# A change to a kernel

A Trainium2 kernel in raw Bass. Each change is traced through the code before it is run; then its result is given, and at the end why.

## The inputs

From the reference program:

~~~python
D_MODEL = 1024
BATCH = 1
SEQ = 512
DEPTH = 2
DEC_BATCH = 8
DEC_SEQ = 1
PAST_LEN = 4096
PAGE_SIZE = 128
A_HEADS = 8
A_NOPE = 64
A_ROPE = 32
A_V = 64
A_Q_LORA = 384
A_KV_LORA = 256
ROPE_BASE = 10000.0
ATT_BLOCK = 128
SM_SCALE = (A_NOPE + A_ROPE) ** -0.5
B_HEADS = 4
B_DK = 128
B_DV = 128
B_CHUNK = 16
C_WIDTH = D_MODEL
C_KERNEL = 3
D_FF = ((8 * D_MODEL // 3 + 127) // 128) * 128
RMS_EPS = 1e-6
N_AB_LAYERS = (DEPTH + 1) // 2
N_C_LAYERS = DEPTH // 2
AB_SPLITS = (A_Q_LORA, A_KV_LORA, A_ROPE, B_HEADS * B_DK, B_HEADS * B_DK, B_HEADS * B_DV, B_HEADS * B_DV)
AB_IN = A_Q_LORA + A_KV_LORA + A_ROPE + 2 * B_HEADS * B_DK + 2 * B_HEADS * B_DV
AB_MIX = A_HEADS * A_V + B_HEADS * B_DV
kernel_name = 'hybrid_mla_hgrn2_shortconv_macaron_step'
_drawn_inputs = setup_inputs
def setup_inputs(seed: int = 0) -> dict:
    key = jax.random.key(seed)
    ks = jax.random.split(key, 24)
    f32 = jnp.float32
    n_pages = PAST_LEN // PAGE_SIZE
    n_pool = (DEC_BATCH * n_pages * 5) // 4
    def w(k, shape, fan_in):
        return jax.random.normal(k, shape, f32) * (fan_in ** -0.5)
    def gain(k, shape):
        return 1.0 + 0.05 * jax.random.normal(k, shape, f32)
    page_table = jax.random.permutation(ks[6], n_pool)[:DEC_BATCH * n_pages].reshape(DEC_BATCH, n_pages).astype(jnp.int32)
    return {
        'x_prompt': jax.random.normal(ks[0], (BATCH, SEQ, D_MODEL), f32),
        'x_sample': jax.random.normal(ks[1], (DEC_BATCH, DEC_SEQ, D_MODEL), f32),
        'cache_ckv': jax.random.normal(ks[2], (N_AB_LAYERS, n_pool, PAGE_SIZE, A_KV_LORA), f32),
        'cache_kpe': jax.random.normal(ks[3], (N_AB_LAYERS, n_pool, PAGE_SIZE, A_ROPE), f32),
        'state_hgrn': 0.5 * jax.random.normal(ks[4], (N_AB_LAYERS, DEC_BATCH, B_HEADS, B_DK, B_DV), f32),
        'state_conv': jax.random.normal(ks[5], (N_C_LAYERS, DEC_BATCH, C_KERNEL - 1, C_WIDTH), f32),
        'page_table': page_table,
        'norm_g': gain(ks[7], (DEPTH, 3, D_MODEL)),
        'final_norm_g': gain(ks[8], (D_MODEL,)),
        'w_ffn_gate': w(ks[9], (DEPTH, 2, D_MODEL, D_FF), D_MODEL),
        'w_ffn_up': w(ks[10], (DEPTH, 2, D_MODEL, D_FF), D_MODEL),
        'w_ffn_down': w(ks[11], (DEPTH, 2, D_FF, D_MODEL), D_FF),
        'w_in_ab': w(ks[12], (N_AB_LAYERS, D_MODEL, AB_IN), D_MODEL),
        'g_q_lora': gain(ks[13], (N_AB_LAYERS, A_Q_LORA)),
        'g_kv_lora': gain(ks[14], (N_AB_LAYERS, A_KV_LORA)),
        'w_uq': w(ks[15], (N_AB_LAYERS, A_Q_LORA, A_HEADS * (A_NOPE + A_ROPE)), A_Q_LORA),
        'w_ukv': w(ks[16], (N_AB_LAYERS, A_KV_LORA, A_HEADS * (A_NOPE + A_V)), A_KV_LORA),
        'hgrn_lower_bound': 0.1 * jax.random.normal(ks[17], (DEPTH + 1, B_HEADS * B_DK), f32),
        'g_hgrn_out': gain(ks[18], (N_AB_LAYERS, B_DV)),
        'w_out_ab': w(ks[19], (N_AB_LAYERS, AB_MIX, D_MODEL), AB_MIX),
        'w_in_c': w(ks[20], (N_C_LAYERS, D_MODEL, 3 * C_WIDTH), D_MODEL),
        'w_conv_c': w(ks[21], (N_C_LAYERS, C_KERNEL, C_WIDTH), C_KERNEL),
        'w_out_c': w(ks[22], (N_C_LAYERS, C_WIDTH, D_MODEL), C_WIDTH),
    }
def setup_inputs(seed=0):
    import zlib
    import numpy as np
    out = dict(_drawn_inputs(seed))
    spreads = {}
    factors = {'cache_ckv': 2.826, 'cache_kpe': 5.191, 'g_q_lora': 8.0}
    for name, (base, spread) in spreads.items():
        noise = np.random.default_rng([zlib.crc32(name.encode()), seed]).standard_normal(out[name].shape)
        drawn = base * np.exp(spread * noise) if base else spread * noise
        out[name] = jnp.asarray(drawn.astype(out[name].dtype))
    for name, factor in factors.items():
        out[name] = (out[name] * factor).astype(out[name].dtype)
    return out
~~~

## The kernel

This version passes the check below. Parts that the changes do not touch are left out, as marked.

~~~python
from contextlib import ExitStack
import numpy as np
import concourse.bass as bass
from concourse import mybir
from concourse.alu_op_type import AluOpType as ALU
F32 = mybir.dt.float32
F32R = mybir.dt.float32r
I32 = mybir.dt.int32
ACT = mybir.ActivationFunctionType
AX = mybir.AxisListType
P = 128
D_MODEL, SEQ, BATCH_D, D_FF = 1024, 512, 8, 2816
NT = SEQ + BATCH_D
# ... lines 14 to 16 left out
HEADS, NOPE, ROPE, VDIM, Q_LORA, KV_LORA = 8, 64, 32, 64, 384, 256
QC, CC = Q_LORA // P, KV_LORA // P
BH, DK = 4, 128
CHUNK = 16
PAGE, PAGES, POOL = 128, 32, 320
SM_SCALE = (NOPE + ROPE) ** -0.5
EPS = 1e-6
NEG = -1e30
# ... lines 25 to 40 left out
    U0[_name], G0[_name] = _u, _g
    _u, _g = _u + _units, _g + _groups
# ... lines 43 to 64 stand in the diff
    with ctx:
        sems = {}
        def S(name):
            if name not in sems:
                sems[name] = ctx.enter_context(nc.semaphore(name))
            return sems[name]
# ... lines 71 to 77 left out
        TOK = NT * 4
# ... lines 79 to 82 left out
        at_t = top[0]
        t1, t2, t3, acc = [tile(n, [P, NT]) for n in ("t1", "t2", "t3", "acc")]
        r = tile("r", [P, NT])
        cst = tile("cst", [P, C_W])
# ... lines 87 to 89 left out
        at_kpe = top[0]
        k_pe = tile("k_pe", [P, NT])
        rope_r = tile("rope_r", [P, NT])
        lb = tile("lb", [P, 4, BH])
        at_h = top[0]
        h_hi = tile("h_hi", [P, KC, NT], F32R)
        h_lo = tile("h_lo", [P, KC, NT], F32R)
        at_a = top[0]
        a_hi = tile("a_hi", [P, FC, NT], F32R)
        a_lo = tile("a_lo", [P, FC, NT], F32R)
        at_e = top[0]
        def tiles_at(start, *specs):
            out = []
            for name, shape, *dt in specs:
                out.append(tile(name, shape, dt[0] if dt else F32, offset=start))
                start += (int(np.prod(shape[1:])) * 4 + 31) // 32 * 32
            assert start <= nc.sbuf_usable_end, (name, start, nc.sbuf_usable_end)
# ... lines 107 to 114 stand in the diff
                                               ("v_t", [P, BLOCKS, HEADS * VDIM]), ("prob", [P, 10, P]), ("prob_t", [P, 10, P]))
        cq_hi, cq_lo, ckv_hi, ckv_lo, squares = tiles_at(
            at_h, ("cq_hi", [P, QC, NT], F32R), ("cq_lo", [P, QC, NT], F32R), ("ckv_hi", [P, CC, NT], F32R),
            ("ckv_lo", [P, CC, NT], F32R), ("squares", [P, 4, NT]))
        st0, st1, v_diag0 = tiles_at(at_h + 10 * TOK, *[(n, [P, BH, P]) for n in ("st0", "st1", "v_diag0")])
# ... lines 120 to 163 stand in the diff
        def split_hi(n0, step=None):
            n = n0 if step is None else n0 + step
            slot = n0 % 3
            nc.scalar.wait_ge(S(f"w_loaded{slot}"), 16 * (n0 // 3 + 1) + (0 if step is None else step.loads))
# ... lines 168 to 182 left out
        def multiply(slot, g, hi, lo, k0, chunks, first, last, wait_chunk=None):
# ... lines 184 to 218 left out
        def chunk_act(res, d, dd, split=True):
# ... lines 220 to 231 left out
        def chunk_dve(res, d, dd, split=True):
# ... lines 233 to 259 left out
        def over(eng, peel, total, per, body, tail=0):
# ... lines 261 to 274 left out
        def tri(b):
            return b * (b + 1) // 2
# ... lines 277 to 311 stand in the diff
                skip_runtime_bounds_check_because="DVE has clamped the entries to the pool")
            return [values[JOB * e:JOB * (e + 1)] for e in range(jobs)]
        @block.sync
        def _(sp):
# ... lines 316 to 329 left out
            sp.dma_start(pages[:], dram["pages"]).then_inc(S("pages_loaded"), 16)
            n_cache = -(-(U0["ab_out"] + 3) // 3) * 3
            stream(3, n_cache)
            sp.wait_ge(S("pages_ready"), 1)
# ... lines 334 to 340 stand in the diff
                    if k % 4 == 0:
# ... lines 342 to 349 stand in the diff
                sp.wait_ge(S("y_ready"), n + 1)
                sp.dma_start(dram["y"][:, n], x[:, n, :]).then_inc(S("y_stored"), 16)
            sp.wait_ge(S("y_stored"), 16 * KC)
        @block.gpsimd
        def _(pool):
# ... lines 355 to 379 left out
            for b in range(BATCH_D):
                pool.wait_ge(S("s_new"), b + 1)
# ... lines 382 to 399 stand in the diff
            pool.dma_start(dram["conv_s"][:, :, 1, :], c_last[:]).then_inc(S("conv_s_stored"), 16)
# ... lines 401 to 405 left out
        def _(act):
# ... lines 407 to 483 left out
            def hgrn():
                def keep(m):
                    act.wait_ge(S("att_mm"), m + 1)
                    if m >= 3:
                        act.wait_ge(S("o_mm"), m - 2)
                    act.activation(kdv[m % 3][:].rearrange("p a d -> p (a d)"), bank[m % 2][:, 0:2 * P], ACT.Copy).then_inc(S("kv_kept"), 1)
# ... lines 490 to 512 left out
                for h in range(BH):
                    for hf in range(2):
                        act.wait_ge(S("o_summed"), 2 * h + hf + 1)
                        act.activation(o_fac[:, h, half[hf]], bank[4 + (2 * h + hf) % 4][:, 0:HALF], ACT.Ln,
                                       bias=cst[:, C_EPS:C_EPS + 1], scale=1.0 / DK).then_inc(S("o_log"), 1)
# ... lines 518 to 530 left out
            def qkv():
                n0 = U0["uq"]
                for h in range(HEADS):
                    for hf in range(2):
# ... lines 535 to 538 left out
                        act.activation(t2[NOPE:NOPE + ROPE, half[hf]], t1[NOPE + ROPE:P, half[hf]], ACT.Copy).then_inc(S("q_moved"), 1)
# ... lines 540 to 562 stand in the diff
                        act.wait_ge(S("max_scaled"), i + 1)
                        if b == 0 and i:
                            act.wait_ge(S("p_transposed"), 3 * i)
                        act.activation(prob[:, tri(b):tri(b + 1), :].rearrange("p a k -> p (a k)"), score_at[b], ACT.Exp,
                                       bias=mx_p[:, 1, b:b + 1], scale=SM_SCALE, accum_out=sum_p[:, 0, b:b + 1]) \
                            .then_inc(S("p_exp"), 1)
                    if 14 <= t < 17:
# ... lines 570 to 574 left out
                        act.activation(prob_t[:, 4 * e:4 * e + size, :].rearrange("p a k -> p (a k)"),
                                       bank[5 + e][:, 0:size * P], ACT.Copy).then_inc(S("pt_kept"), 1)
                    if t == 25:
# ... lines 578 to 619 stand in the diff
                    act.activation(m_hi[rows, i // 2, SEQ:NT], bank[0][rows, i * BATCH_D:(i + 1) * BATCH_D], ACT.Copy) \
# ... lines 621 to 665 left out
        def _(dve):
# ... lines 667 to 774 left out
            def hgrn():
# ... lines 776 to 845 left out
                for b in range(BATCH_D):
# ... lines 847 to 851 left out
                    for h in range(BH):
                        last = dve.scalar_tensor_tensor(s_b[:, h, :], bank[4 + b % 2][:, h * P:(h + 1) * P], k_all[:, h, SEQ + b:SEQ + b + 1],
# ... lines 854 to 874 left out
            def qkv():
# ... lines 876 to 884 left out
                for h in range(HEADS):
# ... lines 886 to 898 left out
                    if h in (2, 5, 7):
# ... lines 900 to 925 stand in the diff
                        dve.wait_ge(S("s_mm"), BLOCKS * i + max(b, 1) + 1)
                        s = score_at[b]
                        dve.tensor_tensor(s[:, b * P:(b + 1) * P], s[:, b * P:(b + 1) * P], causal, ALU.add).then_inc(S("s_masked"), 1)
# ... lines 929 to 942 left out
                    if t == 25:
                        rows = slice(i % 2 * VDIM, (i % 2 + 1) * VDIM)
                        dve.wait_ge(S("oa_hi_done"), i + 1)
                        dve.tensor_tensor(m_lo[rows, i // 2, 0:SEQ], bank[4][rows, :], m_hi[rows, i // 2, 0:SEQ], ALU.subtract) \
# ... lines 947 to 1010 stand in the diff
                    dve.wait_ge(S("oa_hi_done"), 2 * HEADS)
                    dve.tensor_tensor(m_lo[rows, i // 2, SEQ:NT], bank[0][rows, i * BATCH_D:(i + 1) * BATCH_D],
                                      m_hi[rows, i // 2, SEQ:NT], ALU.subtract).then_inc(S("oa_lo_done"), 1)
# ... lines 1014 to 1109 left out
        def _(pe):
# ... lines 1111 to 1185 left out
                def scores(m):
                    h, b = divmod(m, BLOCKS)
                    if m >= 2:
                        pe.wait_ge(S("kv_kept"), m - 1)
                        pe.wait_ge(S("att_masked"), m - 1)
                    nc.tensor.transpose(bank[m % 2][:, 0:P], kd[:, h, o_block(h, b)], ident)
                    nc.tensor.transpose(bank[m % 2][:, P:2 * P], z[:, Z_I + h, o_block(h, b)], ident)
                    mm(bank[m % 2][:, 2 * P:3 * P], ke[:, h, o_block(h, b)], qe[:, h, o_block(h, b)], start=True, stop=True) \
                        .then_inc(S("att_mm"), 1)
# ... lines 1195 to 1301 left out
            def attention():
# ... lines 1303 to 1311 left out
                def own_queries():
                    for c in range(CC):
                        for h in range(HEADS):
                            last = mm(bank[2][:, c * HB + h * BATCH_D:c * HB + (h + 1) * BATCH_D], w_uk[:, h, c * P:(c + 1) * P],
                                      q_t[0:NOPE, h, SEQ:NT], start=True, stop=True)
                    last.then_inc(S("q_lat_mm"), 1)
                def own_scores():
                    pe.wait_ge(S("q_own_ready"), 1)
                    for b in range(BATCH_D):
# ... lines 1321 to 1366 stand in the diff
                        if i:
                            pe.wait_ge(S("pt_kept"), 3 * (i - 1) + max(b, 1))
# ... lines 1369 to 1375 left out
                    if 20 <= t < 20 + BLOCKS:
# ... lines 1377 to 1384 left out
                        if b == BLOCKS - 1:
# ... lines 1386 to 1436 stand in the diff
                    pr_heads = slice(i // 2 * 2, i // 2 * 2 + 2)
# ... lines 1438 to 1470 left out
    both = np.stack([gate, up], axis=1).reshape(-1, P, UNIT)
# ... lines 1472 to 1477 left out
def lay_out(i):
    w_in = i["w_in_ab"][0]
    cuts = np.cumsum([Q_LORA, KV_LORA, ROPE, BH * DK, BH * DK, BH * DK])
    c_q, c_kv, k_pe, q_b, f_b, i_b, g_b = np.split(w_in, cuts, axis=1)
# ... lines 1482 to 1501 left out
    cst = np.zeros((P, C_W), np.float32)
# ... lines 1503 to 1505 left out
    inv = np.power(np.float32(10000.0), -np.arange(0, ROPE, 2, dtype=np.float32) / np.float32(ROPE)).astype(np.float32)
# ... lines 1507 to 1511 left out
    cst[:, C_CAUSAL:C_CAUSAL + P] = np.where(t[None, :] <= t[:, None], 0.0, NEG)
# ... lines 1513 to 1519 stand in the diff
    both = np.concatenate([lat, i["cache_kpe"][0]], axis=2).reshape(POOL, PAGE, SK, SR).transpose(0, 3, 2, 1)
# ... lines 1521 to 1529 left out
OUTS = {"y": (P, KC, NT), "ckv": (P, CC, NT), "k_pe": (ROPE, NT), "state_p": (P, BH, P), "state_s": (BATCH_D, P, BH, P),
        "conv_p": (P, KC, 2), "conv_s": (P, KC, 2, BATCH_D)}
def kernel(**inputs):
# ... lines 1533 to 1542 left out
    y, ckv, k_pe, state_p, state_s, conv_p, conv_s = (got[f"out_{k}"] for k in OUTS)
    y = y.transpose(2, 1, 0).reshape(NT, D_MODEL)
    ckv = ckv.transpose(2, 1, 0).reshape(NT, KV_LORA)
    k_pe = k_pe.T
# ... lines 1547 to 1551 left out
~~~

## The check

Each version is built for the chip and then run in the instruction-level simulator with its race detector on. The run must end, and the outputs must be finite and agree with the reference within bounds. A version can fail by a data race, a semaphore race, a deadlock, NaN or inf, wrong values, a read of memory that it has not written, or a refusal by the build. The simulator fills memory that was never written with NaN and refuses most reads of bytes that still belong to an earlier tile.

## Change 1, to the kernel above

~~~diff
--- before.py
+++ after.py
@@ -43,22 +43,22 @@
 N_UNITS = _u
 BLOCKS = SEQ // P
 CH_BLK = P // CHUNK
-GRP = 4
-N_GRP = PAGES // GRP
-G_ROWS = N_GRP * HEADS
 JOB = 2
 SK = 3
 SR = (KV_LORA + ROPE) // SK
 S_W = SK * P
-S_RING, V_RING, HI_RING = 6, 6, 5
+RING = 8
+COLG = 4
+CG = P // COLG
 JOBS_SEQ = PAGES // JOB
+QUADS = JOBS_SEQ // COLG
 S_JOBS = BATCH_D * JOBS_SEQ
-LAG = JOBS_SEQ + 10
-WINDOW = 3 * (G_ROWS - HEADS) + 2 * HEADS
+S_COLS = PAGES // COLG * PAGE
+LAG = JOBS_SEQ + 8
 assert N_UNITS % 3 == 0
 READS = {"ffn0": 0, "ab": 1, "ffn1": 2, "ffn2": 3, "c": 4, "ffn3": 5}
 FFN_NO = {"ffn0": 0, "ffn1": 1, "ffn2": 2, "ffn3": 3}
-C_IDENT, C_ONES, C_ROPE, C_CAUSAL, C_INTRA, C_CHUNK, C_EPS, C_SEL, C_W = 0, 128, 256, 776, 904, 1032, 1040, 1041, 1057
+C_IDENT, C_ONES, C_ROPE, C_CAUSAL, C_INTRA, C_CHUNK, C_EPS, C_SEL, C_W = 0, 128, 256, 776, 904, 1032, 1040, 1041, 1169
 G_NORM, G_FINAL, G_Q, G_KV, G_LB, G_OUT, G_CONV, G_W = 0, 48, 56, 59, 61, 73, 74, 98
 def build(nc, dram):
     ctx = ExitStack()
@@ -107,8 +107,8 @@
             return out
         m_hi, m_lo = tiles_at(at_a + 28 * TOK, ("m_hi", [P, KC, NT], F32R), ("m_lo", [P, KC, NT], F32R))
         z, = tiles_at(at_a, ("z", [P, AB_UNITS, NT]))
-        k_all, bcum, qe, ke, kd = tiles_at(at_a + 22 * TOK, ("k_all", [P, BH, NT]), ("bcum", [P, BH, SEQ]),
-                                           ("qe", [P, BH, SEQ]), ("ke", [P, BH, SEQ]), ("kd", [P, BH, SEQ]))
+        k_all, bcum, qe, ke, kd, decay = tiles_at(at_a + 22 * TOK, ("k_all", [P, BH, NT]), ("bcum", [P, BH, SEQ]),
+                                           ("qe", [P, BH, SEQ]), ("ke", [P, BH, SEQ]), ("kd", [P, BH, SEQ]), ("decay", [P, BH, SEQ // CHUNK]))
         v_blk = tiles_at(at_a + 26 * TOK, ("v_blk0", [P, CH_BLK, P]), ("v_blk1", [P, CH_BLK, P]))
         o_fac, = tiles_at(at_a + 26 * TOK, ("o_fac", [P, BH, NT]))
         q_t, k_t, v_t, prob, prob_t = tiles_at(at_a, ("q_t", [P, HEADS, NT]), ("k_t", [P, HEADS, SEQ]),
@@ -120,44 +120,36 @@
         st2, st3, v_diag1 = tiles_at(at_e, *[(n, [P, BH, P]) for n in ("st2", "st3", "v_diag1")])
         st, v_diag = [st0, st1, st2, st3], [v_diag0, v_diag1]
         ckv, = tiles_at(at_h + 14 * TOK, ("ckv", [P, CC, NT]))
-        rings = tiles_at(at_h, *[(f"s_raw{i}", [P, JOB, S_W]) for i in range(S_RING)],
-                         *[(f"v_raw{i}", [P, JOB, KV_LORA]) for i in range(V_RING)],
-                         ("o_sb", [P, CC * P]), ("mx_p", [P, 2, BLOCKS]), ("sum_p", [P, 2, BLOCKS]),
-                         ("mx", [P, 1]), ("mx_row", [P, HEADS]), ("mx_rep", [P, G_ROWS]), ("shift", [P, 1]),
-                         ("row_sum", [P, 1]), ("inv0", [P, 1]), ("inv1", [P, 1]), ("own", [P, BATCH_D]),
-                         ("p_own0", [P, 2 * HEADS]), ("p_own1", [P, 2 * HEADS]))
-        s_raw, v_raw = rings[:S_RING], rings[S_RING:S_RING + V_RING]
-        o_sb, mx_p, sum_p, mx, mx_row, mx_rep, shift, row_sum, inv0, inv1, own, p_own0, p_own1 = rings[S_RING + V_RING:]
-        rests = tiles_at(at_h, *[(f"s_rest{i}", [P, JOB, S_W], F32R) for i in range(S_RING)],
-                           *[(f"v_rest{i}", [P, JOB, KV_LORA], F32R) for i in range(V_RING)])
-        rest = {at.name: over_it for at, over_it in zip(rings, rests)}
-        assert (S_RING * JOB * S_W + (V_RING - 1) * JOB * KV_LORA) * 4 < 14 * TOK and at_h + 16 * TOK == at_a
-        inv, p_own = [inv0, inv1], [p_own0, p_own1]
+        *s_raw, v_raw0, v_raw1, mx_p, sum_p, mx_a, mx, shift, row_sum, row_tot, p_ownc, inv0, inv1, mx_row = tiles_at(
+            at_h, *[(f"s_raw{i}", [P, JOB, S_W]) for i in range(RING)], *[(f"v_raw{i}", [P, JOB, KV_LORA]) for i in range(2)],
+            ("mx_p", [P, 2, BLOCKS]), ("sum_p", [P, 2, BLOCKS]),
+            *[(n, [P, 1]) for n in ("mx_a", "mx", "shift", "row_sum", "row_tot", "p_ownc", "inv0", "inv1")], ("mx_row", [P, CG]))
+        assert RING * JOB * S_W * 4 + 2 * JOB * KV_LORA * 4 + 10 * 32 + CG * 4 <= 14 * TOK and at_h + 16 * TOK == at_a
+        inv = [inv0, inv1]
         w_uv, = tiles_at(at_h, ("w_uv", [P, CC, HEADS, VDIM]))
-        s_ring, decay, *kdv_att = tiles_at(
-            at_e, ("s_ring", [P, 2 * CH_BLK, P]), ("decay", [P, BH, SEQ // CHUNK]),
+        s_ring, *kdv_att = tiles_at(
+            at_e, ("s_ring", [P, 2 * CH_BLK, P]),
             *[(f"kdv{i}", [P, 2, P]) for i in range(3)], *[(f"att{i}", [P, P]) for i in range(3)])
         kdv, att = kdv_att[:3], kdv_att[3:]
-        c_hi0, c_hi1, c_hi2, q_win = tiles_at(at_e, ("c_hi0", [P, JOB, S_W], F32R), ("c_hi1", [P, JOB, S_W], F32R),
-                                              ("c_hi2", [P, JOB, S_W], F32R), ("q_win", [P, 2, SK, WINDOW], F32R))
-        c_hi4, ckv_s = tiles_at(at_kpe, ("c_hi4", [P, JOB, S_W], F32R), ("ckv_s", [P, CC, BATCH_D]))
-        c_hi3, self_row, q_s, q_own, o_lat = tiles_at(
-            at_a + (HEADS * (NT + SEQ + BLOCKS * VDIM) + 20 * P) * 4, ("c_hi3", [P, JOB, S_W], F32R), ("self_row", [P, CC * P]),
-            ("q_s", [P, BATCH_D, SK, HEADS]), ("q_own", [P, BATCH_D, CC, HEADS]), ("o_lat", [P, CC, HEADS, BATCH_D]))
-        assert 4 * (HEADS * (NT + SEQ + BLOCKS * VDIM) + 20 * P + JOB * S_W + (CC + SK * HEADS // 16) * P + 2 * P) <= 28 * TOK
-        c_hi = [c_hi0, c_hi1, c_hi2, c_hi3, c_hi4]
-        s_all, s_lo, p_all, p_t0, p_t1 = tiles_at(
-            at_t, ("s_all", [P, GRP * P + 1]), ("s_lo", [P, GRP * P]), ("p_all", [P, GRP * P + 1]),
-            ("p_t0", [P, GRP, N_GRP, 2 * HEADS], F32R), ("p_t1", [P, GRP, N_GRP, 2 * HEADS], F32R))
-        p_t = [p_t0, p_t1]
+        v_raw = [v_raw0, v_raw1] + tiles_at(at_e, *[(f"v_raw{i}", [P, JOB, KV_LORA]) for i in range(2, RING)])
+        ckv_s, o_sb, mx_rep, p_own0, p_own1, own = tiles_at(
+            at_kpe + TOK, ("ckv_s", [P, CC, BATCH_D]), ("o_sb", [P, CC * P]), ("mx_rep", [P, P]), ("p_own0", [P, CG]),
+            ("p_own1", [P, CG]), ("own", [P, BATCH_D]))
+        assert (CC * BATCH_D + CC * P + P + 2 * CG + BATCH_D) * 4 <= TOK
+        p_own = [p_own0, p_own1]
+        self_row, q_s, q_own, o_lat = tiles_at(
+            at_a + (HEADS * (NT + SEQ + BLOCKS * VDIM) + 20 * P) * 4, ("self_row", [P, CC * P]),
+            ("q_s", [P, BATCH_D, SK, CG]), ("q_own", [P, BATCH_D, CC, HEADS]), ("o_lat", [P, CC, HEADS, BATCH_D]))
+        assert 4 * (HEADS * (NT + SEQ + BLOCKS * VDIM) + 20 * P + CC * P + BATCH_D * SK * CG + 2 * P) <= 28 * TOK
+        s_all, p_t = tiles_at(at_t, ("s_all", [P, S_COLS]), ("p_t", [P, S_COLS]))
+        assert 2 * S_COLS * 4 <= 4 * TOK
         s_fin, = tiles_at(at_t, ("s_fin", [P, BH, P]))
         w_uk, = tiles_at(at_a + 36 * TOK, ("w_uk", [NOPE, HEADS, KV_LORA]))
         v_ext, c_tail, c_last = tiles_at(at_a, ("v_ext", [P, 2 + NT]), ("c_tail", [P, KC, 2]), ("c_last", [P, KC, BATCH_D]))
         bank = [ctx.enter_context(nc.psum_tensor(f"bank{i}", [P, 512], F32)) for i in range(8)]
         ident = cst[:, C_IDENT:C_IDENT + P]
         ones = cst[:, C_ONES:C_ONES + P]
-        sel = cst[:, C_SEL:C_SEL + 2 * HEADS]
-        p_turned = bank[3][:, 0:GRP * G_ROWS].rearrange("p (j g h) -> p j g h", j=GRP, h=HEADS)
+        sel = cst[:, C_SEL:C_SEL + P]
         half = [slice(0, HALF), slice(HALF, NT)]
         def pair(g, hf):
             return bank[2 * (g % 3) + hf][:, 0:HALF]
@@ -277,35 +269,18 @@
         score_at = [bank[5][:, 0:P], bank[5][:, P:3 * P], bank[6][:, 0:3 * P], bank[7][:, 0:4 * P]]
         HB = HEADS * BATCH_D
         Q_S_STEPS = SK + 2
-        def s_job(k):
-            return k + max(0, k - LAG)
-        def v_job(k):
-            return k + min(S_JOBS, k + LAG + 1)
-        def place(kind, k):
-            if kind == "s":
-                return "s", s_raw, k, s_job
-            if k % 4 == 3:
-                return "u", v_raw[4:], k // 4, lambda m: v_job(4 * m + 3)
-            return "v", v_raw[:4], k // 4 * 3 + k % 4, lambda m: v_job(m // 3 * 4 + m % 3)
-        def slot_of(kind, k):
-            _, slots, m, _ = place(kind, k)
-            return slots[m % len(slots)]
-        def rest_of(kind, k):
-            return rest[slot_of(kind, k).name]
         def load_job(eng, kind, k, page_numbers):
-            name, slots, m, number = place(kind, k)
-            ring = len(slots)
-            if m >= ring:
-                eng.wait_ge(S("job_done"), number(m - ring) + 1)
+            slots = s_raw if kind == "s" else v_raw
+            if k >= RING:
+                eng.wait_ge(S(f"{kind}_done"), k // COLG - RING // COLG + 1)
             rows, lo, width = (SR, 0, S_W) if kind == "s" else (PAGE, SR * S_W, KV_LORA)
             for j in range(JOB):
-                eng.dma_start(slots[m % ring][0:rows, j, :],
+                eng.dma_start(slots[k % RING][0:rows, j, :],
                               dram["cache"][bass.ds(page_numbers[j], 1), lo:lo + rows * width].rearrange("a (p w) -> (a p) w", w=width)) \
-                    .then_inc(S(f"{name}_loaded{m % ring}"), 16)
-        def pages_loaded(eng, kind, k):
-            name, slots, m, _ = place(kind, k)
-            ring = len(slots)
-            eng.wait_ge(S(f"{name}_loaded{m % ring}"), 16 * JOB * (m // ring + 1))
+                    .then_inc(S(f"{kind}_loaded{k % RING}"), 16)
+        def quad_loaded(eng, kind, q):
+            for j in range(COLG):
+                eng.wait_ge(S(f"{kind}_loaded{(COLG * q + j) % RING}"), 16 * JOB * (COLG * q // RING + 1))
         def page_numbers(eng, k, jobs):
             _, values = nc.values_load_multi_w_load_instructions(
                 pages[0:1, k * JOB:(k + jobs) * JOB], engines=[eng.engine], min_val=0, max_val=POOL - 1,
@@ -334,7 +309,7 @@
             sp.wait_ge(S("v_kept"), BLOCKS)
             sp.wait_ge(S("k_done"), HEADS)
             sp.wait_ge(S("q_ready"), 2 * HEADS)
-            for m in range(2):
+            for m in range(len(st)):
                 sp.wait_ge(S(f"st_stored{m}"), 16 * BATCH_D // len(st))
             for k in range(S_JOBS + LAG):
                 if k < S_JOBS:
@@ -342,8 +317,6 @@
                         numbers = page_numbers(sp, k, 4)
                     load_job(sp, "s", k, numbers[k % 4])
                 if k >= LAG and (k - LAG) % 4 == 3:
-                    if k - LAG < 8:
-                        sp.wait_ge(S("q_s_ready"), Q_S_STEPS)
                     load_job(sp, "v", k - LAG, page_numbers(sp, k - LAG, 1)[0])
             stream(n_cache, N_UNITS)
             for n in range(KC):
@@ -382,18 +355,18 @@
                 pool.dma_start(dram["state_s"][b], st[b % len(st)][:]).then_inc(S(f"st_stored{b % len(st)}"), 16)
                 if 1 <= b and b + 3 < BATCH_D:
                     state_in(b + 3)
-            pool.memset(q_win[:].bitcast(F32), 0.0).then_inc(S("att_cleared"), 1)
-            for b in range(2):
-                pool.memset(p_own[b][:], 0.0).then_inc(S("att_cleared"), 1)
             pool.wait_ge(S("pages_ready"), 1)
             pool.wait_ge(S("v_kept"), BLOCKS)
             pool.wait_ge(S("k_done"), HEADS)
             pool.wait_ge(S("q_ready"), 2 * HEADS)
+            for m in range(len(st)):
+                pool.wait_ge(S(f"st_stored{m}"), 16 * BATCH_D // len(st))
             for k in range(S_JOBS):
                 if k % 4 == 0:
                     numbers = page_numbers(pool, k, 3)
                 if k % 4 < 3:
                     load_job(pool, "v", k, numbers[k % 4])
+            pool.wait_ge(S("s_done"), BATCH_D * QUADS)
             pool.dma_start(w_uv[:], dram["w_uv"]).then_inc(S("w_uv_loaded"), 16)
             pool.wait_ge(S("conv_kept"), 2 * KC)
             pool.dma_start(dram["conv_p"], c_tail[:]).then_inc(S("conv_p_stored"), 16)
@@ -540,23 +513,6 @@
                     if h in (2, 5, 7):
                         prefetch(n0 + (2, 5, 7).index(h))
             def attention():
-                def split(kind, rows, width, k, n):
-                    pages_loaded(act, kind, k)
-                    if n >= HI_RING:
-                        act.wait_ge(S("job_done"), n - HI_RING + 1)
-                    if n == HI_RING - 1:
-                        act.wait_ge(S("own_mm"), 1)
-                        act.wait_ge(S("k_pe_stored"), 16)
-                    act.activation(c_hi[n % HI_RING][0:rows, :, 0:width], slot_of(kind, k)[0:rows], ACT.Copy).then_inc(S("c_hi_done"), 1)
-                def queries(i):
-                    if i == 0:
-                        act.wait_ge(S("att_cleared"), 3)
-                        for m in (2, 3):
-                            act.wait_ge(S(f"st_stored{m}"), 16 * BATCH_D // len(st))
-                        act.wait_ge(S("q_s_ready"), Q_S_STEPS)
-                    if i >= 2:
-                        act.wait_ge(S("job_done"), s_job(JOBS_SEQ * (i - 1) - 1) + 1)
-                    act.activation(q_win[0:SR, i % 2, :, G_ROWS - HEADS:G_ROWS], q_s[0:SR, i], ACT.Copy).then_inc(S("q_win_hi"), 1)
                 def prompt(i, t):
                     if 7 <= t < 11:
                         b = t - 7
@@ -578,42 +534,40 @@
                         rows = slice(i % 2 * VDIM, (i % 2 + 1) * VDIM)
                         act.wait_ge(S("o_a_mm"), i + 1)
                         act.activation(m_hi[rows, i // 2, 0:SEQ], bank[4][rows, :], ACT.Copy).then_inc(S("oa_hi_done"), 1)
+                def keep(i, n):
+                    act.wait_ge(S("s_done"), QUADS * i + 2 * (n + 1))
+                    if i and n == 0:
+                        act.wait_ge(S("p_turned"), 2 * i)
+                    act.activation(s_all[:, 512 * n:512 * (n + 1)], bank[n][:], ACT.Copy).then_inc(S("s_kept"), 1)
                 def softmax(i, d):
-                    if d == 2:
-                        act.wait_ge(S("job_done"), s_job(JOBS_SEQ * (i + 1) - 1) + 1)
-                        if i:
-                            act.wait_ge(S("s_added"), i)
-                        act.activation(s_lo[0:G_ROWS, :], bank[i % 2][G_ROWS:P, :], ACT.Copy).then_inc(S("s_lo_kept"), 1)
+                    if d == 1:
+                        keep(i, 1)
                     if d == 8:
                         act.wait_ge(S("shift_ready"), i + 1)
                         if i:
-                            act.wait_ge(S("p_turned"), i)
-                        act.activation(p_all[0:G_ROWS, :], s_all[0:G_ROWS, :], ACT.Exp, bias=shift[0:G_ROWS, :], scale=SM_SCALE,
-                                       accum_out=row_sum[0:G_ROWS, :]).then_inc(S("s_exp"), 1)
+                            act.wait_ge(S("row_ready"), i)
+                            act.wait_ge(S("self_turned"), i)
+                        act.activation(s_all[:], s_all[:], ACT.Exp, bias=shift[:], scale=SM_SCALE, accum_out=row_sum[:]).then_inc(S("s_exp"), 1)
+                        act.activation(p_ownc[:], own[:, i:i + 1], ACT.Exp, bias=shift[:], scale=SM_SCALE).then_inc(S("s_exp"), 1)
                     if d == 10:
-                        act.wait_ge(S("p_turned"), i + 1)
-                        if i >= 2:
-                            act.wait_ge(S("pv_done"), i - 1)
-                        act.activation(p_t[i % 2][:, :, :, 0:HEADS], p_turned, ACT.Copy).then_inc(S("p_hi_kept"), 1)
-                        act.activation(p_own[i % 2][0:1, 0:HEADS], bank[3][0:1, 256:256 + HEADS], ACT.Copy).then_inc(S("p_hi_kept"), 1)
-                    if d == 13:
-                        act.wait_ge(S("self_turned"), i + 1)
+                        act.wait_ge(S("p_turned"), 2 * i + 1)
+                        if i:
+                            act.wait_ge(S("v_done"), QUADS * i)
+                        act.activation(p_t[:, 0:512], bank[3][:], ACT.Copy).then_inc(S("p_t_ready"), 1)
+                    if d == 14:
+                        act.wait_ge(S("inv_ready"), i + 1)
                         if i:
                             act.wait_ge(S("pv_done"), i)
-                        act.activation(self_row[0:1, :], bank[3][0:1, 0:CC * P], ACT.Copy).then_inc(S("self_kept"), 1)
-                queries(0)
+                        act.activation(p_own[i % 2][0:1, :], bank[3][0:1, 0:CG], ACT.Copy).then_inc(S("self_kept"), 1)
+                        act.activation(self_row[0:1, :], bank[3][0:1, 256:256 + CC * P], ACT.Copy).then_inc(S("self_kept"), 1)
                 for k in range(S_JOBS + LAG):
-                    if k < S_JOBS:
-                        split("s", SR, S_W, k, s_job(k))
                     for i in (k // JOBS_SEQ - 1, k // JOBS_SEQ):
                         if 0 <= i < HEADS:
                             prompt(i, k - i * JOBS_SEQ)
-                    if k >= LAG:
-                        split("v", PAGE, KV_LORA, k - LAG, v_job(k - LAG))
+                    if k < S_JOBS and k % JOBS_SEQ == 11:
+                        keep(k // JOBS_SEQ, 0)
                     if JOBS_SEQ <= k < S_JOBS + JOBS_SEQ:
                         softmax(k // JOBS_SEQ - 1, k % JOBS_SEQ + 1)
-                    if k % JOBS_SEQ == 9 and k // JOBS_SEQ + 1 < BATCH_D:
-                        queries(k // JOBS_SEQ + 1)
                 for i in range(HEADS):
                     rows = slice(i % 2 * VDIM, (i % 2 + 1) * VDIM)
                     act.wait_ge(S("os_a_mm"), 1)
@@ -900,26 +854,19 @@
                         prefetch(n0 + (2, 5, 7).index(h))
                 rotated(2 * HEADS - 1)
             def attention():
+                dve.memset(q_s[:], 0.0).then_inc(S("att_cleared"), 1)
+                dve.memset(own[:], NEG).then_inc(S("att_cleared"), 1)
+                dve.wait_ge(S("att_cleared"), 2)
                 dve.wait_ge(S("q_lat_mm"), 1)
                 for c in range(SK):
                     rows = slice(0, min(SR, KV_LORA - c * SR))
-                    dve.tensor_copy(q_s[rows, :, c, :].rearrange("p b h -> p h b"),
+                    dve.tensor_copy(q_s[rows, :, c, 0:HEADS].rearrange("p b h -> p h b"),
                                     bank[1][rows, c * HB:(c + 1) * HB].rearrange("p (h b) -> p h b", h=HEADS)).then_inc(S("q_s_ready"), 1)
-                dve.tensor_copy(q_s[NOPE:NOPE + ROPE, :, SK - 1, :].rearrange("p b h -> p h b"), q_t[NOPE:NOPE + ROPE, :, SEQ:NT]) \
+                dve.tensor_copy(q_s[NOPE:NOPE + ROPE, :, SK - 1, 0:HEADS].rearrange("p b h -> p h b"), q_t[NOPE:NOPE + ROPE, :, SEQ:NT]) \
                     .then_inc(S("q_s_ready"), 1)
                 dve.wait_ge(S("ckv_stored"), 16)
                 dve.tensor_copy(ckv_s[:], ckv[:, :, SEQ:NT]).then_inc(S("q_s_ready"), 1)
-                dve.memset(s_all[0:G_ROWS, GRP * P:GRP * P + 1], NEG).then_inc(S("own_kept"), 1)
                 causal = cst[:, C_CAUSAL:C_CAUSAL + P]
-                def split(kind, rows, width, k, n):
-                    dve.wait_ge(S("c_hi_done"), n + 1)
-                    dve.tensor_tensor(rest_of(kind, k)[0:rows], slot_of(kind, k)[0:rows], c_hi[n % HI_RING][0:rows, :, 0:width],
-                                      ALU.subtract) \
-                        .then_inc(S("c_lo_done"), 1)
-                def queries(i):
-                    dve.wait_ge(S("q_win_hi"), i + 1)
-                    dve.tensor_tensor(q_win[0:SR, i % 2, :, 2 * G_ROWS - HEADS:2 * G_ROWS], q_s[0:SR, i],
-                                      q_win[0:SR, i % 2, :, G_ROWS - HEADS:G_ROWS], ALU.subtract).then_inc(S("q_win_ready"), 1)
                 def prompt(i, t):
                     if 2 <= t < 6:
                         b = t - 2
@@ -947,64 +894,58 @@
                             .then_inc(S("oa_lo_done"), 1)
                 def softmax(i, d):
                     if d == 3:
-                        dve.wait_ge(S("s_lo_kept"), i + 1)
-                        if i:
-                            dve.wait_ge(S("s_exp"), i)
-                        else:
-                            dve.wait_ge(S("own_kept"), 2)
-                        dve.tensor_tensor(s_all[0:G_ROWS, 0:GRP * P], bank[i % 2][0:G_ROWS, :], s_lo[0:G_ROWS, :], ALU.add).then_inc(S("s_added"), 1)
-                        dve.tensor_copy(s_all[0:HEADS, GRP * P:GRP * P + 1], own[0:HEADS, i:i + 1]).then_inc(S("s_own"), 1)
-                        dve.wait_ge(S("s_added"), i + 1)
-                        dve.wait_ge(S("s_own"), i + 1)
-                        dve.reduce_max(mx[0:G_ROWS, :], s_all[0:G_ROWS, :], AX.X).then_inc(S("mx_taken"), 1)
+                        dve.wait_ge(S("s_kept"), 2 * i + 2)
+                        if i == 0:
+                            dve.wait_ge(S("own_kept"), 1)
+                        dve.reduce_max(mx_a[:], s_all[:], AX.X).then_inc(S("mx_taken"), 1)
+                        dve.wait_ge(S("mx_taken"), 2 * i + 1)
+                        dve.tensor_tensor(mx[:], mx_a[:], own[:, i:i + 1], ALU.max).then_inc(S("mx_taken"), 1)
                     if d == 5:
                         dve.wait_ge(S("mx_turned"), i + 1)
-                        dve.reduce_max(mx_row[0:1, :], bank[3][0:1, 0:G_ROWS].rearrange("p (g h) -> p h g", h=HEADS), AX.X).then_inc(S("mx_copied"), 1)
+                        dve.reduce_max(mx_row[0:1, :], bank[3][0:1, 0:P].rearrange("p (g h) -> p h g", h=CG), AX.X).then_inc(S("mx_copied"), 1)
                         dve.wait_ge(S("mx_copied"), 2 * i + 1)
-                        dve.tensor_copy(mx_rep[0:1, :].rearrange("p (g h) -> p g h", h=HEADS),
-                                        mx_row[0:1, :].unsqueeze(1).to_broadcast([1, N_GRP, HEADS])).then_inc(S("mx_copied"), 1)
+                        dve.tensor_copy(mx_rep[0:1, :].rearrange("p (g h) -> p g h", h=CG),
+                                        mx_row[0:1, :].unsqueeze(1).to_broadcast([1, COLG, CG])).then_inc(S("mx_copied"), 1)
                     if d == 7:
                         dve.wait_ge(S("mx_spread"), i + 1)
-                        dve.tensor_scalar(shift[0:G_ROWS, :], bank[3][0:G_ROWS, 64:65], -SM_SCALE, None, ALU.mult).then_inc(S("shift_ready"), 1)
-                    if d == 10:
-                        dve.wait_ge(S("p_hi_kept"), 2 * i + 2)
-                        dve.tensor_tensor(p_t[i % 2][:, :, :, HEADS:2 * HEADS], p_turned, p_t[i % 2][:, :, :, 0:HEADS], ALU.subtract) \
-                            .then_inc(S("p_t_ready"), 1)
-                        dve.reciprocal(inv[i % 2][0:2 * HEADS, :], bank[3][0:2 * HEADS, 320:321]).then_inc(S("p_t_ready"), 1)
+                        dve.tensor_scalar(shift[:], bank[3][:, P:P + 1], -SM_SCALE, None, ALU.mult).then_inc(S("shift_ready"), 1)
+                    if d == 9:
+                        dve.wait_ge(S("s_exp"), 2 * i + 2)
+                        dve.tensor_tensor(row_tot[:], row_sum[:], p_ownc[:], ALU.add).then_inc(S("row_ready"), 1)
+                    if d == 12:
+                        dve.wait_ge(S("p_turned"), 2 * i + 2)
+                        if i:
+                            dve.wait_ge(S("v_done"), QUADS * i)
+                        dve.tensor_copy(p_t[:, 512:S_COLS], bank[3][:]).then_inc(S("p_t_ready"), 1)
+                    if d == 14:
+                        dve.wait_ge(S("self_turned"), i + 1)
+                        dve.reciprocal(inv[i % 2][:], bank[3][:, P:P + 1]).then_inc(S("inv_ready"), 1)
                 def result(i, e):
                     if e == JOBS_SEQ + 1:
                         dve.wait_ge(S("pv_done"), i + 1)
-                        dve.wait_ge(S("p_t_ready"), 2 * i + 2)
+                        dve.wait_ge(S("inv_ready"), i + 1)
                         if i:
                             dve.wait_ge(S("o_turned"), i)
-                        dve.tensor_scalar(o_sb[0:2 * HEADS, :], bank[2][0:2 * HEADS, 0:CC * P], inv[i % 2][0:2 * HEADS, :], None, ALU.mult) \
-                            .then_inc(S("o_sb_kept"), 1)
-                    if e == JOBS_SEQ + 6:
+                        dve.tensor_scalar(o_sb[:], bank[2][:, 0:CC * P], inv[i % 2][:], None, ALU.mult).then_inc(S("o_sb_kept"), 1)
+                    if e == JOBS_SEQ + 8:
                         dve.wait_ge(S("o_turned"), i + 1)
                         dve.tensor_copy(o_lat[:, :, :, i], bank[3][:, 0:CC * HEADS].rearrange("p (c h) -> p c h", c=CC)).then_inc(S("o_lat_ready"), 1)
-                queries(0)
                 for k in range(S_JOBS + LAG):
-                    if k < S_JOBS:
-                        split("s", SR, S_W, k, s_job(k))
-                        if k == 1:
-                            dve.wait_ge(S("q_lat_mm"), 2)
-                            dve.tensor_copy(q_own[:].rearrange("p b c h -> p c h b"),
-                                            bank[2][:, 0:CC * HB].rearrange("p (c h b) -> p c h b", c=CC, h=HEADS)).then_inc(S("q_own_ready"), 1)
-                        if k == 3:
-                            dve.wait_ge(S("own_mm"), 1)
-                            dve.tensor_copy(own[0:HEADS, :], bank[3][0:HEADS, 0:BATCH_D]).then_inc(S("own_kept"), 1)
+                    if k == 1:
+                        dve.wait_ge(S("q_lat_mm"), 2)
+                        dve.tensor_copy(q_own[:].rearrange("p b c h -> p c h b"),
+                                        bank[2][:, 0:CC * HB].rearrange("p (c h b) -> p c h b", c=CC, h=HEADS)).then_inc(S("q_own_ready"), 1)
+                    if k == 3:
+                        dve.wait_ge(S("own_mm"), 1)
+                        dve.tensor_copy(own[0:HEADS, :], bank[3][0:HEADS, 0:BATCH_D]).then_inc(S("own_kept"), 1)
                     for i in (k // JOBS_SEQ - 1, k // JOBS_SEQ):
                         if 0 <= i < HEADS:
                             prompt(i, k - i * JOBS_SEQ)
-                    if k >= LAG:
-                        split("v", PAGE, KV_LORA, k - LAG, v_job(k - LAG))
                     if JOBS_SEQ <= k < S_JOBS + JOBS_SEQ:
                         softmax(k // JOBS_SEQ - 1, k % JOBS_SEQ + 1)
                     if k >= LAG + JOBS_SEQ:
                         result((k - LAG) // JOBS_SEQ - 1, (k - LAG) % JOBS_SEQ + JOBS_SEQ)
-                    if k % JOBS_SEQ == 9 and k // JOBS_SEQ + 1 < BATCH_D:
-                        queries(k // JOBS_SEQ + 1)
-                for e in range(JOBS_SEQ, JOBS_SEQ + 7):
+                for e in range(JOBS_SEQ, JOBS_SEQ + 9):
                     result(BATCH_D - 1, e)
                 for i in range(HEADS):
                     rows = slice(i % 2 * VDIM, (i % 2 + 1) * VDIM)
@@ -1321,46 +1262,38 @@
                         out = bank[3][0:HEADS, b:b + 1]
                         for c in range(CC):
                             mm(out, q_own[:, b, c, :], ckv_s[:, c, b:b + 1], start=c == 0, stop=False)
-                        last = mm(out, q_s[NOPE:NOPE + ROPE, b, SK - 1, :], k_pe[NOPE:NOPE + ROPE, SEQ + b:SEQ + b + 1], start=False, stop=True)
+                        last = mm(out, q_s[NOPE:NOPE + ROPE, b, SK - 1, 0:HEADS], k_pe[NOPE:NOPE + ROPE, SEQ + b:SEQ + b + 1], start=False, stop=True)
                     last.then_inc(S("own_mm"), 1)
                 pe.wait_ge(S("v_kept"), BLOCKS)
-                def scores(k):
-                    i, e = divmod(k, JOBS_SEQ)
-                    n = s_job(k)
-                    g, at_c = e // 2, e % 2 * JOB * P
-                    hi, lo = c_hi[n % HI_RING], rest_of("s", k)
-                    if e == 0:
-                        pe.wait_ge(S("q_win_ready"), i + 1)
-                        if i == 1:
-                            pe.wait_ge(S("q_s_ready"), Q_S_STEPS)
-                        if i >= 2:
-                            pe.wait_ge(S("s_added"), i - 1)
-                    pe.wait_ge(S("c_lo_done"), n + 1)
-                    win = slice((G_ROWS - HEADS) - HEADS * g, (G_ROWS - HEADS) - HEADS * g + P)
-                    out = bank[i % 2][:, at_c:at_c + JOB * P].rearrange("p (j t) -> p j t", j=JOB)
+                def scores(n):
+                    i, q = divmod(n, QUADS)
+                    if i == 0 and q == 0:
+                        pe.wait_ge(S("q_s_ready"), Q_S_STEPS)
+                    if i and q % 2 == 0:
+                        pe.wait_ge(S("s_kept"), 2 * i - 1 + q // 2)
+                    quad_loaded(pe, "s", n)
                     for c in range(SK):
-                        for moving in (hi, lo):
-                            last = mm(out, q_win[0:SR, i % 2, c, win], moving[0:SR, :, c * P:(c + 1) * P],
-                                      start=e == 0 and c == 0 and moving is hi, stop=e == JOBS_SEQ - 1 and c == SK - 1 and moving is lo)
-                    last.then_inc(S("job_done"), 1)
-                def values(k):
-                    i, e = divmod(k, JOBS_SEQ)
-                    n = v_job(k)
-                    hi, lo = c_hi[n % HI_RING], rest_of("v", k)
-                    out = bank[2][0:2 * HEADS, 0:KV_LORA]
-                    if e == 0:
-                        pe.wait_ge(S("p_t_ready"), 2 * i + 2)
-                        if i:
-                            pe.wait_ge(S("o_sb_kept"), i)
-                    pe.wait_ge(S("c_lo_done"), n + 1)
-                    for j in range(JOB):
-                        g, page = divmod(JOB * e + j, GRP)
-                        for moving in (hi, lo):
-                            last = mm(out, p_t[i % 2][:, page, g, :], moving[:, j, 0:KV_LORA], start=e == 0 and j == 0 and moving is hi, stop=False)
-                    last.then_inc(S("job_done"), 1)
-                    if e == JOBS_SEQ - 1:
-                        pe.wait_ge(S("self_kept"), i + 1)
-                        mm(out, p_own[i % 2][0:1, :], self_row[0:1, :], start=False, stop=True).then_inc(S("pv_done"), 1)
+                        for j in range(COLG):
+                            out = bank[q // 2][CG * j:CG * (j + 1), q % 2 * JOB * P:(q % 2 + 1) * JOB * P].rearrange("p (j t) -> p j t", j=JOB)
+                            last = mm(out, q_s[0:SR, i, c, :], s_raw[(COLG * n + j) % RING][0:SR, :, c * P:(c + 1) * P],
+                                      start=q % 2 == 0 and c == 0, stop=q % 2 == 1 and c == SK - 1)
+                    last.then_inc(S("s_done"), 1)
+                def values(n):
+                    i, q = divmod(n, QUADS)
+                    if q == 0 and i:
+                        pe.wait_ge(S("o_sb_kept"), i)
+                    if q % 2 == 0:
+                        pe.wait_ge(S("p_t_ready"), 2 * i + 1 + q // 2)
+                    quad_loaded(pe, "v", n)
+                    for w in range(JOB):
+                        for j in range(COLG):
+                            at_p = (JOB * q + w) * P + CG * j
+                            last = mm(bank[2][CG * j:CG * (j + 1), 0:KV_LORA], p_t[:, at_p:at_p + CG], v_raw[(COLG * n + j) % RING][:, w, :],
+                                      start=q == 0 and w == 0, stop=q == QUADS - 1 and w == JOB - 1 and j > 0)
+                    last.then_inc(S("v_done"), 1)
+                    if q == QUADS - 1:
+                        pe.wait_ge(S("self_kept"), 2 * i + 2)
+                        mm(bank[2][0:CG, 0:KV_LORA], p_own[i % 2][0:1, :], self_row[0:1, :], start=False, stop=True).then_inc(S("pv_done"), 1)
                 def prompt(i, t):
                     if t < BLOCKS:
                         b = t
@@ -1386,51 +1319,58 @@
                             last.then_inc(S("o_a_mm"), 1)
                 def softmax(i, d):
                     if d == 3:
-                        pe.wait_ge(S("mx_taken"), i + 1)
-                        if i == 0:
-                            pe.wait_ge(S("own_kept"), 2)
+                        pe.wait_ge(S("mx_taken"), 2 * i + 2)
+                        if i:
+                            pe.wait_ge(S("self_kept"), 2 * i)
+                            pe.wait_ge(S("inv_ready"), i)
                         if i >= 2:
                             pe.wait_ge(S("o_lat_ready"), i - 1)
-                        mm(bank[3][0:1, 0:G_ROWS], mx[0:G_ROWS, :], ident[0:G_ROWS, 0:G_ROWS], start=True, stop=True).then_inc(S("mx_turned"), 1)
+                        mm(bank[3][0:1, 0:P], mx[:], ident, start=True, stop=True).then_inc(S("mx_turned"), 1)
                     if d == 5:
                         pe.wait_ge(S("mx_copied"), 2 * i + 2)
-                        mm(bank[3][0:G_ROWS, 64:65], mx_rep[0:1, :], ones[0:1, 0:1], start=True, stop=True).then_inc(S("mx_spread"), 1)
-                    if d == 8:
-                        pe.wait_ge(S("s_exp"), i + 1)
-                        for j in range(GRP):
-                            nc.tensor.transpose(bank[3][:, j * G_ROWS:(j + 1) * G_ROWS], p_all[0:G_ROWS, j * P:(j + 1) * P], ident[0:G_ROWS, 0:G_ROWS])
-                        nc.tensor.transpose(bank[3][0:1, 256:320], p_all[0:G_ROWS, GRP * P:GRP * P + 1], ident[0:G_ROWS, 0:G_ROWS])
-                        mm(bank[3][0:2 * HEADS, 320:321], sel[0:G_ROWS, :], row_sum[0:G_ROWS, :], start=True, stop=True).then_inc(S("p_turned"), 1)
-                    if d == 11:
+                        mm(bank[3][:, P:P + 1], mx_rep[0:1, :], ones[0:1, 0:1], start=True, stop=True).then_inc(S("mx_spread"), 1)
+                    if d in (9, 11):
+                        n = (d - 9) // 2
+                        pe.wait_ge(S("s_exp"), 2 * i + 1)
+                        if n:
+                            pe.wait_ge(S("p_t_ready"), 2 * i + 1)
+                        for j in range(4):
+                            last = nc.tensor.transpose(bank[3][:, j * P:(j + 1) * P], s_all[:, (4 * n + j) * P:(4 * n + j + 1) * P], ident)
+                        last.then_inc(S("p_turned"), 1)
+                    if d == 13:
                         pe.wait_ge(S("p_t_ready"), 2 * i + 2)
+                        pe.wait_ge(S("row_ready"), i + 1)
+                        mm(bank[3][0:1, 0:P], p_ownc[:], ident, start=True, stop=True)
+                        mm(bank[3][:, P:P + 1], sel, row_tot[:], start=True, stop=True)
                         for c in range(CC):
-                            last = nc.tensor.transpose(bank[3][0:1, c * P:(c + 1) * P], ckv_s[:, c, i:i + 1], ident)
+                            last = nc.tensor.transpose(bank[3][0:1, 256 + c * P:256 + (c + 1) * P], ckv_s[:, c, i:i + 1], ident)
                         last.then_inc(S("self_turned"), 1)
                 def result(i, e):
-                    if e == JOBS_SEQ + 4:
+                    if e == JOBS_SEQ + 6:
                         pe.wait_ge(S("o_sb_kept"), i + 1)
-                        pe.wait_ge(S("self_kept"), min(i + 2, BATCH_D))
+                        pe.wait_ge(S("self_kept"), 2 * min(i + 2, BATCH_D))
+                        pe.wait_ge(S("inv_ready"), min(i + 2, BATCH_D))
                         for c in range(CC):
-                            last = mm(bank[3][:, c * HEADS:(c + 1) * HEADS], o_sb[0:2 * HEADS, c * P:(c + 1) * P], sel[0:2 * HEADS, 0:HEADS],
+                            last = mm(bank[3][:, c * HEADS:(c + 1) * HEADS], o_sb[:, c * P:(c + 1) * P], sel[:, 0:HEADS],
                                       start=True, stop=True)
                         last.then_inc(S("o_turned"), 1)
                 for k in range(S_JOBS + LAG):
-                    if k < S_JOBS:
-                        scores(k)
-                        if k == 0:
-                            own_queries()
-                        if k == 2:
-                            own_scores()
+                    if k == 0:
+                        own_queries()
+                    if k == 2:
+                        own_scores()
+                    if k < S_JOBS and k % COLG == COLG - 1:
+                        scores(k // COLG)
                     for i in (k // JOBS_SEQ - 1, k // JOBS_SEQ):
                         if 0 <= i < HEADS:
                             prompt(i, k - i * JOBS_SEQ)
-                    if k >= LAG:
-                        values(k - LAG)
+                    if k >= LAG and (k - LAG) % COLG == COLG - 1:
+                        values((k - LAG) // COLG)
                     if JOBS_SEQ <= k < S_JOBS + JOBS_SEQ:
                         softmax(k // JOBS_SEQ - 1, k % JOBS_SEQ + 1)
                     if k >= LAG + JOBS_SEQ:
                         result((k - LAG) // JOBS_SEQ - 1, (k - LAG) % JOBS_SEQ + JOBS_SEQ)
-                result(BATCH_D - 1, JOBS_SEQ + 4)
+                result(BATCH_D - 1, JOBS_SEQ + 6)
                 pe.wait_ge(S("w_uv_loaded"), 16)
                 pe.wait_ge(S("o_lat_ready"), BATCH_D)
                 for i in range(HEADS):
@@ -1513,7 +1453,7 @@
     cst[:, C_INTRA:C_INTRA + P] = (t[:, None] <= t[None, :]) & (t[:, None] // CHUNK == t[None, :] // CHUNK)
     cst[:, C_CHUNK:C_CHUNK + CH_BLK] = t[:, None] // CHUNK == np.arange(CH_BLK)[None, :]
     cst[:, C_EPS] = EPS
-    cst[:, C_SEL:C_SEL + 2 * HEADS] = t[:, None] % HEADS == np.arange(2 * HEADS)[None, :] % HEADS
+    cst[:, C_SEL:C_SEL + P] = t[:, None] % CG == t[None, :] % CG
     scan = np.broadcast_to((np.arange(SEQ) % CHUNK != 0).astype(np.float32), (P, SEQ))
     x = np.concatenate([i["x_prompt"].reshape(SEQ, D_MODEL), i["x_sample"].reshape(BATCH_D, D_MODEL)])
     lat = i["cache_ckv"][0]
~~~

### Trace

1. The hunks in order.
 - Constants: the `GRP`/`WINDOW` family goes; `RING = 8`, `COLG = 4`, `CG = 32`, `QUADS = 4`, `S_COLS = 1024`, `LAG = 24` arrive; `cst` grows by 112 columns.
 - Tiles: `decay` moves behind `kd`; rings, small tiles, `q_s`, `own`, `s_all`, `p_t` are relaid; `c_hi`, `rest` and `q_win` go.
 - Loads: `load_job` uses `s_done`/`v_done`; `quad_loaded` waits on the slots' `loaded` semaphores.
 - SP: waits on all four `st_stored`, drops a `q_s_ready` wait.
 - Pool: drops memsets, adds `st_stored` waits and `s_done` before `w_uv`.
 - ACT: splits go; `keep` and a new `softmax`.
 - DVE: memsets of `q_s` and `own`, new softmax and result.
 - PE: quads of column-tiled matmuls in banks 0, 1, 2; bank 3 softmax steps; reordered loop.
 - Host: `sel` is 128 wide.

2. Space at `at_h`. TOK = 2080, so 14 TOK = 29120. The sum is 8*3072 + 2*2048 + 2*32 + 8*32 + 128 = 24576 + 4096 + 64 + 256 + 128 = 29120. The tiles end exactly where `ckv` begins, so the assert's `<=` holds. The starred unpack leaves eight `s_raw`, and the other names follow the specs' order.

3. Space elsewhere. `rope_r`'s area holds 64+1024+512+128+128+32 = 1888 of 2080. `q_s` ends at 55552 past `at_a` and `o_lat` at 56576, under 58240. `s_all` plus `p_t` is 8192 of 8320. At `at_e` the old maximum was 9216+4416 = 13632; the new one is 8192+3072+1536 = 12800, while `cst` pushes the base up 448. The end falls, so space fits.

4. Does `decay` in its new place lose data? It spans 86848..87360 past `at_a`, clear of `w_uk` (74880..83072) but inside `m_lo`, like `kd`. The `m_lo` writes of the hgrn part are left out. The printed `o_summed` steps come after the chunk scan that would consume `decay`, which suggests, without proving, that it is dead by then.

5. Ring aliases. `s_raw6`, `s_raw7`, `v_raw0`, `v_raw1` lie over `st0`, `st1`, `v_diag0`; `v_raw2..7` lie over `st2`, `st3`, `v_diag1`, `s_ring`, `kdv`, `att`. Both issuers now run `for m in range(len(st))` over `st_stored`, plus `v_kept`, `k_done`, `q_ready`, which follow the PE's hgrn reads. `w_uv` covers `s_raw0` and part of `s_raw1`, and `S("s_done"), BATCH_D * QUADS` = 32 is all 128 jobs read.

6. Ring counts. k=8 waits done >= 8//4-2+1 = 1, quad 0; k=12 waits 2; k=127 waits 30, quad 29, which used slots 4..7. `quad_loaded` for n=0,1 waits 32, for n=2 waits 64, for n=31 waits 512. Two DMAs per slot make 32 per round, and the next round starts only after the reading quad is done, so the mixed-completion hazard on one semaphore does not arise. V slots 3 and 7 are SP's alone, the others Pool's.

7. Do the column tiles clear one another's bits? Scores write `bank[q // 2][CG * j:...]`: q=0 starts each of four quadrants at columns 0..255; q=1 uses columns 256..511 with no start. The Trainium skill's PSUM page gives the zero region as bank times quadrants written, so j=1 leaves j=0 alone, and q=1 finds clear bits and overwrites. In `values`, start is at q=0, w=0 once per quadrant, and the self row adds to quadrant 0 only. Outputs start at 0/32/64/96, M is 32, K is 96, 128 or 1, and both operands are F32. These are legal tile positions.

8. Index meaning. Row 32j+h, column q*256+w*128+t holds page 2(4q+j)+w. Block 2q+w of `s_all`, transposed, has columns 32j+h; `at_p = (JOB*q+w)*P + CG*j` with `v_raw[(4n+j)%8][:, w]` is the same page. `sel` sums rows equal modulo 32, both for totals and, through `sel[:, 0:HEADS]`, for outputs. The normaliser agrees.

9. Could the padding heads yield NaN? `q_s` is zeroed before the copies behind `att_cleared` 2, so rows h >= 8 score 0, their max is 0, the exponentials are 1 and the total is about 4096. `own` is NEG outside rows 0..7, so `p_ownc` is 0 there. The reciprocals are finite. `q_s` rows 0..95 are filled for all three c.

10. Early memsets on DVE, before `q_lat_mm`. `q_s` covers the tails of `k_all` and of `bcum`/`v_blk0`/`o_fac`; `own` covers `rope_r`. These belong to stages before DVE finished qkv, which consumed PE and ACT results of qkv. The readers of `rope_r` are left out; `rotated` on DVE itself precedes the memset.

11. Banks 0 and 1. `scores` waits `s_kept` 2i-1+q//2: for i=1, q=0 waits 1 (`keep(0,0)`) and q=2 waits 2 (`keep(0,1)`). i=0 waits `q_s_ready` 5, and the increments are 3+1+1. `keep(i,0)` waits `p_turned` 2i, so both halves of the previous `s_all` are transposed.

12. Bank 3. d=3 waits `mx_taken`, `self_kept` 2i, `inv_ready` i, `o_lat_ready` i-1; for i=0 DVE passed `own_kept` before `mx_taken`. d=5 waits the row reads. d=9 follows `s_exp`, which follows DVE's `shift` read. d=11 waits ACT's copy; d=13 waits DVE's. At d=14 ACT waits `inv_ready` i+1, so ACT and DVE never read the bank together. `result(i,22)` falls at d=15 of i+1, waiting `self_kept` 2(i+2) and `inv_ready` i+2. The last call uses 16 and 8, and `o_sb_kept` 8 comes after the copy of `o_lat` for 6.

13. `p_t_ready` has two producers. ACT gives 2i+1; DVE gives 2i+2 only after `p_turned` 2i+2, which PE issues after seeing 2i+1. The next ACT increment follows PE's d=13. The order is fixed, so no semaphore race. Both `p_t` writes wait `v_done` 4i.

14. Deadlock, middle trip i=1. Values quad 3 runs at PE k=39 needing `self_kept` 2 from ACT k=29. ACT's p_t copy at k=41 needs `p_turned` 3 (PE k=40) and `v_done` 4 (k=39). PE `values(4)` at k=43 needs `p_t_ready` 3 and `o_sb_kept` 1 (DVE k=41). DVE d=12 at k=43 needs PE k=42. SP at k=43 needs `s_done` 9 (PE k=35) and, for job 19, `v_done` 3 (PE k=35). Every wait points backwards.

15. With `scores` moved to k=3, do `own_queries` (bank 2) and `prompt(0,0)` (bank 5) lose cover? Formerly `q_win_ready` and `c_lo_done` came first. `v_kept` still stands before; the other waits at the head of PE's attention and in `prompt` are left out. The earlier `q_lat_mm` matmuls need `q_t` of all heads, so the q readers should be done there. The remainder stays open.

16. Weighing: ring counts, bank 3 hand-offs, aliases and indices all hold. The riskiest new access is the four-quadrant accumulation in shared banks, closed by `start=q == 0 and w == 0` per quadrant and its counterpart in scores. Residual doubt rests on the dropped cover in step 15 and `decay`. The forecast is a pass.

Verdict before the run: it passes the check (chance of passing: 77 in 100).

### Result

The version passed the check. It also gave the right result on a Trainium2 chip.

## Why change 1 passed

A near version failed with a data race:

~~~text
PsumBankConflict: PSUM bank conflict (core 0): Activation READ(bank3) and the earlier DVE READ(bank3) both use PSUM bank 3, partitions 0-31, and nothing orders them: the earlier instruction is DVE instruction #708 and engine Activation is only synchronized with DVE instructions through #707.
Prior Instruction I-8943 : DVE Reciprocal wait:S[self_turned]>=1 out=[dt.float32@sb_inv0_122_set:[[1, 128], [1, 1]]] in=[dt.float32@bank3_set+128:[[512, 128], [1, 1]]]  update:S[inv_ready]++1
[cut]
~~~

From that version to this one:

~~~diff
--- before.py
+++ after.py
@@ -556,5 +556,5 @@
                         act.activation(p_t[:, 0:512], bank[3][:], ACT.Copy).then_inc(S("p_t_ready"), 1)
                     if d == 14:
-                        act.wait_ge(S("self_turned"), i + 1)
+                        act.wait_ge(S("inv_ready"), i + 1)
                         if i:
                             act.wait_ge(S("pv_done"), i)
~~~

The easiest place to break was bank 3 at `d == 14`. PE's `self_turned` covers the own-probability row, the `sel` sum and the self row together. DVE then reads `bank[3][:, P:P + 1]` for the reciprocal, while ACT reads `bank[3][0:1, 0:CG]` and `bank[3][0:1, 256:256 + CC * P]`. The columns are disjoint but the bank and partitions 0-31 are shared.

In this version ACT waits `S("inv_ready")` at `i + 1`, which that reciprocal increments, so DVE's read finishes first. PE's next write to the bank waits for both `self_kept` and `inv_ready`.

The near version had ACT wait `self_turned`, the same semaphore the reciprocal waits on. Both could start together. The message names exactly this: the DVE Reciprocal waiting `self_turned>=1` and incrementing `inv_ready`, against an Activation READ of bank 3. The single changed line supplies the missing edge.

The deciding rule is that two engines may not access one PSUM bank and quadrant at once, even when both only read. It comes from the Trainium skill's PSUM page, and the message applies it.

The kernel before the change could wait on `self_turned` safely: its reciprocal raised `p_t_ready`, and PE waited `2 * i + 2` before the transposes that raise `self_turned`.

The trace in hindsight. The forecast was right. Step 12 decided it: it names ACT's wait on `inv_ready` as what keeps the ACT and DVE reads of bank 3 apart, though step 16 ranks the four-quadrant accumulation as riskier.

Step 10 is false in "the tails of `k_all` and of `bcum`". `q_s` spans 52480..55552 past `at_a`; `k_all` ends and `bcum` starts at 54080, so it covers the tail of `k_all` and the head of `bcum`, `v_blk0` and `o_fac`.

Steps 4, 10 and 15 rested partly on left-out lines: the last use of `decay`, the readers of `rope_r`, and the waits before `own_queries` and `prompt(0, 0)`. The pass settles these doubts for this version; the chip result agrees in values.

To carry over. When a change moves two engines' reads of one PSUM bank behind the same producer semaphore, check that one of the reads also waits for the other, since read against read in one bank and quadrant is a conflict.
